# A change to a kernel

A Trainium2 kernel in Tile for eight cores. Each change is traced through the code before it is run; then its result is given, and at the end why.

## The inputs

From the reference program:

~~~python
D_MODEL = 1024
BATCH = 1
SEQ = 512
DEPTH = 1
HEAD_DIM = 64
NORM_EPS = 1e-6
RWKV_HEADS = 8
RWKV_WIDTH = RWKV_HEADS * HEAD_DIM
LORA_DECAY = 64
LORA_AAA = 64
LORA_GATE = 128
RWKV_COLS = 3 * RWKV_WIDTH + LORA_DECAY + LORA_AAA + LORA_GATE
RWKV_SPLITS = (RWKV_WIDTH, 2 * RWKV_WIDTH, 3 * RWKV_WIDTH,
               3 * RWKV_WIDTH + LORA_DECAY, 3 * RWKV_WIDTH + LORA_DECAY + LORA_AAA)
RWKV_GN_EPS = 64e-5
CONV_WIDTH = 512
CONV_K = 3
CONV_COLS = 3 * CONV_WIDTH
ATTN_GROUPS = ((128, 1), (512, 4), (2048, 16))
HEADS_PER_GROUP = 4
ATTN_HEADS = HEADS_PER_GROUP * len(ATTN_GROUPS)
ATTN_WIDTH = ATTN_HEADS * HEAD_DIM
ATTN_COLS = 3 * ATTN_WIDTH
ATTN_OUT_WIDTH = HEADS_PER_GROUP * HEAD_DIM
ALIBI_MAX_EXP = 8.0
N_BRANCH = 3
GATE_COLS = N_BRANCH * D_MODEL
IN_COLS = RWKV_COLS + CONV_COLS + ATTN_COLS + GATE_COLS
IN_SPLITS = (RWKV_COLS, RWKV_COLS + CONV_COLS, RWKV_COLS + CONV_COLS + ATTN_COLS)
D_FF = ((8 * D_MODEL + 767) // 768) * 256
~~~

The reference program's inputs, by name, type and shape, before any split over the cores:

~~~text
x: bfloat16 [1, 512, 1024]
norm_mix_pre: bfloat16 [1, 1024]
norm_mix_post: bfloat16 [1, 1024]
norm_ffn_pre: bfloat16 [1, 1024]
norm_ffn_post: bfloat16 [1, 1024]
w_in: bfloat16 [1, 1024, 8704]
rwkv_mu: bfloat16 [1, 1792]
rwkv_w0: bfloat16 [1, 512]
rwkv_w_up: bfloat16 [1, 64, 512]
rwkv_a0: bfloat16 [1, 512]
rwkv_a_up: bfloat16 [1, 64, 512]
rwkv_g_up: bfloat16 [1, 128, 512]
rwkv_k_k: bfloat16 [1, 512]
rwkv_k_a: bfloat16 [1, 512]
rwkv_r_k: bfloat16 [1, 8, 64]
rwkv_ln_w: bfloat16 [1, 512]
rwkv_ln_b: bfloat16 [1, 512]
conv_w: bfloat16 [1, 3, 512]
w_branch: bfloat16 [1, 1280, 1024]
w_out: bfloat16 [1, 1024, 1024]
w_ffn_in: bfloat16 [1, 1024, 5632]
w_ffn_out: bfloat16 [1, 2816, 1024]
~~~

## The kernel

This version passes the check below. Parts that the changes do not touch are left out, as marked.

~~~python
import math
import ml_dtypes
import numpy as np
import concourse.bass as bass
from concourse import mybir
from concourse.replica_groups import get_cc_xor_peer_info
BF = mybir.dt.bfloat16
F32 = mybir.dt.float32
ACT = mybir.ActivationFunctionType
OP = mybir.AluOpType
AX = mybir.AxisListType
GROUPS = [list(range(8))]
OFF_CONV, OFF_ATT, OFF_GATE = 1792, 3328, 5632
PAD = 16
def input_shard_spec():
    ax = ("core_a", "core_b", "hbm")
    return {
        "x": (None, ax, None),
        "rwkv_w0": (None, ax),
        "rwkv_a0": (None, ax),
        "rwkv_w_up": (None, None, ax),
        "rwkv_a_up": (None, None, ax),
# ... lines 23 to 31 left out
def _tables():
# ... lines 33 to 45 left out
    same = (r % 32 == c % 32).astype(np.float32)
# ... lines 47 to 55 left out
    for pid in range(8):
        h, j = pid // 2, pid % 2
        qi = np.tile(np.arange(128) * 4.0, 2)
# ... lines 59 to 81 left out
def kernel(tc, ins, outs):
# ... lines 83 to 89 left out
    G, SP = nc.gpsimd, nc.sync
    vp = nc.vector.partition_id()
    jv = nc.vector.snap((vp % 2) * 2)
    NOSYNC = mybir.DependencyInfo(mybir.DependencyClass.NoSync, mybir.DependencyReason.DATA)
    class InOrder:
        def __init__(self, eng):
            self.eng, self.last = eng, None
        def __getattr__(self, name):
            f = getattr(self.eng, name)
            def call(*a, **kw):
                i = f(*a, **kw)
                if self.last is not None:
                    tc.add_manual_dep(i.ins, self.last.ins.name, NOSYNC, reason="issue order")
                self.last = i
                return i
            return call
    V, S, T = InOrder(nc.vector), InOrder(nc.scalar), InOrder(nc.tensor)
    U16 = mybir.dt.uint16
    F32R = mybir.dt.float32r
    SYNC = mybir.DependencyInfo(mybir.DependencyClass.Sync, mybir.DependencyReason.DATA)
# ... lines 110 to 112 left out
    ):
        cur = [sb]
        def mk(shape, dt, name, **kw):
            return cur[0].tile(shape, dt, name=name, **kw)
        def mkp(shape, dt, name, **kw):
            return sb.tile(shape, dt, name=name, **kw)
        def bank(tag, shape=(128, 512), dt=F32, name="pt"):
            return ps.tile(list(shape), dt, name=name, tag=tag, bufs={"A": 4, "B": 2, "C": 2}[tag])
        mm, tr = T.matmul, T.transpose
        pending, extra, owed, held = [], [], [0], set()
        def advance(lst, n=0):
            try:
                return next(lst[n])
            except StopIteration:
                lst.pop(n)
                return 0
# ... lines 129 to 151 left out
        def require(g):
            while g in extra:
                held.discard(extra[0])
                advance(extra)
        def need(g):
            for lst in (pending, extra):
                while g in lst:
                    held.discard(lst[0])
                    advance(lst)
            owed[0] = 0
# ... lines 162 to 166 left out
        NQ = 2
        TQ = 64 // NQ
# ... lines 169 to 197 left out
        def param(n):
            nm = ["rwkv_k_k", "rwkv_k_a", "rwkv_r_k", "rwkv_ln_w", "rwkv_ln_b"][n]
            src = ins[nm][0] if nm == "rwkv_r_k" else ins[nm][:]
            return SP.dma_start(out=prm[:, n, :], in_=src.to_broadcast([128, 64]))
        param(0)
        param(1)
        mhalf = mkp([128, 4], F32, "mhalf")
        G.memset(mhalf[:], -0.5)
        ones_bf = mkp([128, 128], BF, "ones_bf")
        G.memset(ones_bf[:], 1.0)
        ones_f = mkp([128, 128], F32, "ones_f")
        G.memset(ones_f[:], 1.0)
        H = mk([128, 8, PAD + 512], BF, "H")
        G.memset(H[:, :, 0:PAD], 0.0)
        Z = mk([128, 2, PAD + 512], BF, "Z")
        G.memset(Z[:, :, 0:PAD], 0.0)
        junk = mk([64, 1024], BF, "junk")
        ss0 = mk([64, 2], F32, "ss0")
        S.activation(junk[:, 0:512], x_own[:, 0:512], ACT.Square, accum_out=ss0[:, 0:1])
        V.scalar_tensor_tensor(junk[:, 512:1024], x_own[:, 512:1024], 1.0, x_own[:, 512:1024], OP.mult, OP.mult, accum_out=ss0[:, 1:2])
        identf = mkp([64, 64], F32, "identf")
        V.tensor_copy(out=identf[:], in_=ident[0:64, 0:64])
        tp = bank("A", (128, 8, 64), BF)
        for k in range(8):
            tr(tp[:, k], x_own[:, k * 128:(k + 1) * 128], ident[0:64, 0:64])
        gps = bank("A", (128, 32), BF)
        tr(gps[:], gn[:], ident[0:32, 0:32])
        gcol = mkp([128, 32], F32, "gcol")
        def gb(n):
            return gcol[:, n * 8:(n + 1) * 8].unsqueeze(2).to_broadcast([128, 8, 64])
        ssa = mk([64, 1], F32, "ssa")
        V.tensor_tensor(ssa[:], ss0[:, 0:1], ss0[:, 1:2], OP.add)
        ssb0 = mk([64, 1], F32, "ssb0")
        V.tensor_scalar(ssb0[:], ssa[:], 1.0 / 1024, 1e-6, OP.mult, OP.add)
        rs0 = mk([64, 1], F32, "rs0")
        G.tensor_tensor(rs0[:], ssb0[:], mhalf[0:64, 0:1], OP.pow)
        xT = mkp([128, 8, 64], BF, "xT")
        S.copy(xT[:], tp[:])
        V.tensor_copy(out=gcol[:], in_=gps[:])
        xg0 = mk([128, 8, 64], F32, "xg0")
        V.tensor_tensor(xg0[:], tp[:], gb(0), OP.mult)
        def bcast_rows(rr, name):
            dgr = mk([64, 64], F32, name + "_dg")
            V.tensor_scalar(dgr[:], identf[:], rr, None, OP.mult)
            prb = bank("B", (128, 64))
            mm(prb[:], lhsT=ones_f[0:64, :], rhs=dgr[:], start=True, stop=True)
            return prb
        rb0 = bcast_rows(rs0[:], "n0")
        h_own = mk([128, 8, 64], BF, "h_own")
        V.tensor_tensor(h_own[:], xg0[:], rb0[:].unsqueeze(1).to_broadcast([128, 8, 64]), OP.mult)
        with tc.collective(replica_groups=GROUPS, shared_outs=[H[:, :, PAD:]], sems=1) as cc:
            (rv,) = cc.sems
# ... lines 250 to 252 left out
        for n in range(2):
            for k in range(8):
                mm(zl[:, n], lhsT=w_lora[:, k, n * 128:(n + 1) * 128], rhs=h_own[:, k], start=n == 0 and k == 0, stop=n == 1 and k == 7)
        z_own = mk([128, 2, 64], BF, "z_own")
        S.copy(z_own[:], zl[:])
        with tc.collective(replica_groups=GROUPS, shared_outs=[Z[:, :, PAD:]], sems=1, stream="z") as cc:
            (rv,) = cc.sems
            inc = cc.remote_dma_broadcast_einops(Z[:, :, PAD:], z_own[:], remote_sem=rv, repeat="R p n t -> S p n (R t)")
            cc.wait_inc(rv, inc, acquire=[Z[:, :, PAD:]])
        def warm(n):
            pw = bank("A")
            for _ in range(n):
                mm(pw[:, 0:128], lhsT=ones_bf[:], rhs=ones_bf[:], start=True, stop=True, skip_group_check=True)
        warm(48)
        gsq = mkp([128, 8, 3], BF, "gsq")
        V.tensor_copy(out=gsq[:, :, 0], in_=ones_bf[:, 0:8])
        gsf = mkp([128, 8], F32, "gsf")
        V.tensor_tensor(gsf[:], gcol[:, 8:16], gcol[:, 8:16], OP.mult)
        V.tensor_copy(out=gsq[:, :, 1], in_=gsf[:])
        V.tensor_tensor(gsq[:, :, 2], gsf[:], gsq[:, :, 1], OP.subtract)
        g12 = mkp([128, 8], F32, "g12")
        V.tensor_tensor(g12[:], gcol[:, 8:16], gcol[:, 16:24], OP.mult)
        xsq = mk([128, 8, 64], BF, "xsq")
        G.tensor_tensor(xsq[:], xT[:], xT[:], OP.mult)
        xg = mkp([128, 8, 64], F32, "xg")
        G.tensor_tensor(xg[:], xT[:], gb(2), OP.mult)
        xg1 = mkp([128, 8, 64], F32, "xg1")
        G.tensor_tensor(xg1[:], xT[:], gb(1), OP.mult)
        sA = mkp([TQ, NQ], F32, "sA")
        mu_f = mk([128, 2], F32, "mu_f")
        V.tensor_copy(out=mu_f[:], in_=mu_c[:])
        omu = mk([128, 2], F32, "omu")
        V.tensor_scalar(omu[:], mu_f[:], -1.0, 1.0, OP.mult, OP.add)
        wr_f = w_rkv[:].rearrange("p k n c -> p k (n c)")
        for q in range(2):
            ks = slice(q * 4, q * 4 + 4)
            V.tensor_tensor(w2[:, ks], wr_f[:, ks], mu_b[:].rearrange("p n c -> p (n c)").unsqueeze(1).to_broadcast([128, 4, 192]), OP.mult)
            V.tensor_tensor(wr_f[:, ks], wr_f[:, ks], w2[:, ks], OP.subtract)
        seen = mk([128, 1], BF, "seen")
        seen_i = V.tensor_copy(out=seen[:], in_=H[:, 0, PAD:PAD + 1])
        def late(out_, in_):
            d = SP.dma_start(out=out_, in_=in_)
            tc.add_manual_dep(d.ins, seen_i.ins.name, SYNC, reason="behind the gather")
        def cols(off, n):
            return w_in[0, :, bass.ds(off, n)].rearrange("(k p) c -> p k c", p=128)
        late(cbf[:, 4:10], d_cbf[:, 4:10])
        w_xk = mk([128, 8, 2, 64], BF, "w_xk")
        late(w_xk[:, :, 0], cols(pid * 64 + (OFF_CONV + 1024), 64))
        late(w_xk[:, :, 1], cols(hd * 64 + (OFF_ATT + 768), 64))
        for n in range(2, 5):
            param(n)
        w_conv = mk([128, 8, 2, 64], BF, "w_conv")
        for s, sec in enumerate([1, 0]):
            late(w_conv[:, :, s, :], cols(pid * 64 + (OFF_CONV + sec * 512), 64))
        g_up = mk([128, 64], BF, "g_up")
        SP.dma_start(out=g_up[:], in_=ins["rwkv_g_up"][0])
# ... lines 309 to 323 left out
        for n in (0, 2):
            late(w_gate[:, :, n, :], cols(pid * 128 + (OFF_GATE + n * 1024), 128))
        x_tok = mkp([128, NQ, 256], BF, "x_tok")
        for j in range(4):
            late(x_tok[j * TQ:(j + 1) * TQ], x[0, :, j * 256:(j + 1) * 256].rearrange("(q t) c -> t q c", q=NQ))
        same = mkp([128, 128], F32, "same")
        late(same[:], d_cf[:, 386:514])
        w_br = mkp([128, 10, 1024], BF, "w_br")
        late(w_br[:, 4:10], ins["w_branch"][0, 512:1280].rearrange("(k p) c -> p k c", p=128))
        late(w_br[:, 0:4], ins["w_branch"][0, 0:512].rearrange("(k p) c -> p k c", p=128))
        w_o = mkp([128, 8, 1024], BF, "w_o")
        late(w_o[:], ins["w_out"][0].rearrange("(k p) c -> p k c", p=128))
        def Hc(k, c, sh=0):
            return H[:, k, PAD - sh + c * 128:PAD - sh + (c + 1) * 128]
        def mb(m, n=2):
            return m.unsqueeze(1).to_broadcast([128, n, 128])
        def bc(ap, n=2):
            return ap.unsqueeze(1).to_broadcast([128, n, 64])
        def bc2(ap):
            return ap.unsqueeze(2).to_broadcast([128, 2, 64])
        tts = [[mk([128, 2, 2, 128], BF, f"tt{n}_{c}") for c in range(2)] for n in range(2)]
        lts = [mk([128, 2, 128], BF, f"lt{c}") for c in range(2)]
# ... lines 346 to 349 left out
        def hs_(k):
            return hsel[:, k].rearrange("p a b -> p (a b)")
        xcs = mk([64, 512], F32, "xcs")
        vat = mk([128, 8, 64], BF, "vat")
# ... lines 354 to 356 left out
        yc_r = mk([64, 8, 32], BF, "yc_r")
        gtr = [mkp([128, 8, 64], BF, f"gtr{n}") for n in range(3)]
        def a2a(dst, src, pat, name):
            with tc.collective(replica_groups=GROUPS, shared_outs=[dst[:]], sems=1, stream=name) as cc:
                (rv,) = cc.sems
                inc = cc.remote_dma_broadcast_einops(dst[:], src[:], remote_sem=rv, rearrange=pat)
                cc.wait_inc(rv, inc, acquire=[dst[:]])
        def g_x():
            px = bank("A")
            for k in range(8):
                mm(px[:], lhsT=w_xk[:, k].rearrange("p a b -> p (a b)"), rhs=H[:, k, PAD:], start=k == 0, stop=k == 7)
                yield 512
            yield None
            S.copy(k0[0:64], px[64:128])
            S.copy(xcs[:], px[0:64])
# ... lines 372 to 389 left out
        def g_v():
            pv = bank("A", (128, 8, 64))
            for c in range(4):
                for k in range(8):
                    mm(pv[:, c], lhsT=Hc(k, c), rhs=w_att[:, k, 5], start=(c == 0 and k == 0), stop=False)
                    yield 64
            for pp in range(2):
                for k in range(8):
                    mm(pv[:, 4 + 2 * pp:6 + 2 * pp], lhsT=hsel[:, k, pp], rhs=w_att[:, k, 6:8], start=False, stop=(pp == 1 and k == 7))
                    yield 128
            yield None
            S.copy(vat[:], pv[:])
        pes, dgs, rls = [None, None], [None, None], [None, None]
        def g_score(pp):
# ... lines 404 to 422 left out
            S.activation(pe[:, 0:512], sA[:], ACT.Exp, bias=nm[:, 2:3], accum_out=l_[:, 0:1])
            S.activation(pe[:, 512:768], sB[:, 0:256], ACT.Exp, bias=nm[:, 2:3], accum_out=l_[:, 1:2])
            rls[pp] = l_
        def g_div(pp, wait):
            for _ in range(wait):
                yield True
            yield None
            rl = mk([128, 2], F32, f"rl{pp}")
            V.tensor_tensor(rl[:, 0:1], rls[pp][:, 0:1], rls[pp][:, 1:2], OP.add)
            V.reciprocal(rl[:, 1:2], rl[:, 0:1])
            dgs[pp] = mk([128, 128], BF, f"dg{pp}")
            V.tensor_scalar(dgs[pp][:], ident, rl[:, 1:2], None, OP.mult)
            yield True
        yc_v = yc_s[:].rearrange("p s (w q) -> p s w q", q=2)
        ptss = [None, None]
        def g_pt(pp):
            pts = ptss[pp] = mk([128, 6, 128], BF, f"pts{pp}")
            for lo, hi in ((0, 4), (4, 6)):
                pt_ps = bank("A", (128, 4, 128))
                for n in range(lo, hi):
                    mm(pt_ps[:, n - lo], lhsT=pes[pp][:, n * 128:(n + 1) * 128], rhs=dgs[pp][:], start=n == lo, stop=n == hi - 1)
                if lo == 0:
                    S.copy(pts[:, lo:hi], pt_ps[:, 0:hi - lo])
                else:
                    V.tensor_copy(out=pts[:, lo:hi], in_=pt_ps[:, 0:hi - lo])
                yield 128 * (hi - lo)
        def g_py(pp, wait):
            for _ in range(wait):
                yield True
            require(vs)
            py = bank("A", (64, 128))
            for n in range(6):
                vi = n if n < 4 else 4 + 2 * pp + (n - 4)
                mm(py[:], lhsT=vat[:, vi], rhs=ptss[pp][:, n], start=n == 0, stop=n == 5)
            V.tensor_copy(out=yc_v[:, :, :, pp], in_=py[:].rearrange("p (s w) -> p s w", s=8))
            if pp == 1:
                a2a(yc_r, yc_s, "R p S t -> S p R t", "yc")
            yield 768
# ... lines 461 to 472 left out
            S.copy(bsb[:], p1[64:128])
            V.tensor_tensor(u[:, 2:514], p1[0:64], xcs[:], OP.mult)
            yield None
            v1 = mk([64, 512], F32, "v1")
            S.activation(v1[:], u[:, 2:514], ACT.Copy, scale=cvw[:, 2:3])
            v2 = xcs
            S.activation(v2[:], u[:, 1:513], ACT.Copy, scale=cvw[:, 1:2])
            G.tensor_tensor(v1[:], v1[:], v2[:], OP.add)
            yield None
            v3 = v2
            S.activation(v3[:], u[:, 0:512], ACT.Copy, scale=cvw[:, 0:1])
            G.tensor_tensor(v1[:], v1[:], v3[:], OP.add)
            G.tensor_tensor(yb_s[:], v1[:].rearrange("p (s t) -> p s t", s=8),
                            bsb[:].rearrange("p (s t) -> p s t", s=8), OP.mult)
            a2a(yb_r, yb_s, "R p S t -> S p R t", "yb")
        def g_gate(n):
            pg = bank("A")
            for k in range(8):
                mm(pg[:], lhsT=w_gate[:, k, n], rhs=H[:, k, PAD:], start=k == 0, stop=k == 7)
                yield 512
            yield None
            tgt = mk([128, 512], F32, f"tgt{n}", tag="tgt", bufs=2)
            S.activation(tgt[:], pg[:], ACT.Tanh, scale=0.5)
            gts = mk([128, 8, 64], BF, f"gts{n}")
            G.tensor_scalar(gts[:], tgt[:].rearrange("p (s t) -> p s t", s=8), 0.5, 0.5, OP.mult, OP.add)
            a2a(gtr[n], gts, "R p S t -> S p R t", f"gate{n}")
        def g_sq():
            pA = bank("A", (TQ, NQ))
            for q in range(NQ):
                for k in range(8):
                    mm(pA[:, q:q + 1], lhsT=xsq[:, k, q * TQ:(q + 1) * TQ], rhs=gsq[:, k, 0:1],
                       start=q == 0 and k == 0, stop=q == NQ - 1 and k == 7)
            yield 256
            yield None
            V.tensor_copy(out=sA[:], in_=pA[:])
        def part(g, n):
            for _ in range(n):
                x_ = next(g, None)
                yield x_
        lmx = [mk([128, 512], F32, f"lmix{n}") for n in range(2)]
        def shift_mix(n, rows_, dst):
            V.scalar_tensor_tensor(dst, Z[rows_, n, PAD - 1:PAD + 511], mu_f[rows_, n:n + 1], lmx[n][rows_], OP.mult, OP.add)
        late_gate = []
        gsb = mk([128, 4, 64], F32, "gsb")
        def g_g():
            gtm = bank("A", (128, 4, 64))
            for c in range(4):
                mm(gtm[:, c], lhsT=late_gate[0][:, c * 128:(c + 1) * 128], rhs=g_up[:], start=c == 0, stop=c == 3)
            yield 256
            yield None
            S.copy(gsb[:], gtm[:])
        rkvs = mk([128, 4, 192], F32, "rkvs")
        kk0 = mk([128, 4, 64], F32, "kk0")
        kksq = mk([128, 4, 64], F32, "kksq")
        kks = mk([128, 4], F32, "kks")
        kksm = mk([128, 4], F32, "kksm")
        kinv = mk([128, 4], F32, "kinv")
        kp = mk([128, 4, 64], F32, "kp")
        kkn = mk([128, 4, 64], F32, "kkn")
        a_tm = mk([128, 4, 128], BF, "a_tm")
        bkr = mk([128, 3, 4, 64], BF, "bkr")
        v_tm = mk([128, 4, 64], BF, "v_tm")
# ... lines 535 to 537 left out
        def g_rkv(c):
            hf, c2 = c // 2, c % 2
            if c2 == 0:
                prs[hf] = bank("B", (128, 2, 256))
            pr = prs[hf]
            for k in range(8):
                mm(pr[:, c2, 0:192], lhsT=Hc(k, c), rhs=wr_f[:, k], start=(c2 == 0 and k == 0), stop=False)
                yield 192
                mm(pr[:, c2, 0:192], lhsT=Hc(k, c, 1), rhs=w2[:, k], start=False, stop=(c2 == 1 and k == 7))
                yield 192
        def kk_norm(hf):
            h2s = slice(hf * 2, hf * 2 + 2)
            pr = prs[hf]
            V.tensor_tensor(kk0[:, h2s], pr[:, :, 64:128], bc(prm[:, 0]), OP.mult)
            S.activation(kksq[:, h2s], kk0[:, h2s], ACT.Square)
            V.tensor_reduce(kks[:, h2s], kksq[:, h2s], AX.X, OP.add)
            V.tensor_scalar(kksm[:, h2s], kks[:, h2s], 1e-12, None, OP.max)
            G.tensor_tensor(kinv[:, h2s], kksm[:, h2s], mhalf[:, 0:2], OP.pow)
        def kk_scale(hf):
            h2s = slice(hf * 2, hf * 2 + 2)
            S.copy(rkvs[:, h2s], prs[hf][:, :, 0:192])
            V.tensor_tensor(kkn[:, h2s], kk0[:, h2s], bc2(kinv[:, h2s]), OP.mult)
            V.scalar_tensor_tensor(a_tm[:, h2s, 0:64], kkn[:, h2s], -1.0, eie[:, 1, h2s], OP.mult, OP.mult)
            V.tensor_tensor(bkr[:, 0, h2s], kka[:, h2s], kkn[:, h2s], OP.mult)
# ... lines 562 to 565 left out
        lx0 = mk([64, 512], F32, "lx0")
        shift_mix(0, slice(0, 64), lx0[:])
        S.activation(lwa[0:64], lx0[:], ACT.Tanh)
        shift_mix(0, slice(64, 128), lwa[64:128])
        S.activation(lmx[1][:], Z[:, 1, PAD:], ACT.Copy, scale=omu[:, 1:2])
        lx1 = lmx[0]
# ... lines 572 to 577 left out
        for c in range(4):
            mm(za_ps[:, c], lhsT=ones_bf[0:1, :], rhs=za0[:], start=c == 0, stop=False)
        for c in range(4):
            mm(za_ps[:, c], lhsT=lwa[:, c * 128:(c + 1) * 128], rhs=w_za[:], start=False, stop=c == 3)
        tz = mk([128, 4, 128], F32, "tz", tag="tgt", bufs=2)
        S.activation(tz[:], za_ps[:], ACT.Tanh, scale=0.5)
# ... lines 584 to 606 left out
        def z_mul(lv, hf):
            zs = mk([128, 2, 128], BF, f"zs{lv}_{hf}", tag=f"zs{hf}", bufs=2)
            V.tensor_tensor(zs[:], zcs[hf][:], mb(cbf[:, 3]), OP.mult)
            return zs
        def gram_t(hf):
            h2s = slice(hf * 2, hf * 2 + 2)
            pab = bank("A", (64, 2, 2, 128), BF)
            for c2 in range(2):
                tr(pab[:, 0, c2], a_tm[:, hf * 2 + c2, 0:64], ident)
                tr(pab[:, 1, c2], bkr[:, 0, hf * 2 + c2], ident)
            V.tensor_copy(out=cm[:, 0:2, h2s], in_=pab[:])
        def gram_l(hf):
            zcs[hf] = bank("C", (128, 2, 128))
            for c2 in range(2):
                c = hf * 2 + c2
                mm(zcs[hf][:, c2], lhsT=cm[:, 0, c], rhs=cm[:, 1, c], start=c2 == 0, stop=c2 == 1)
            plts[hf] = bank("A", (128, 2, 128))
            for c2 in range(2):
                c = hf * 2 + c2
                mm(plts[hf][:, c2], lhsT=cm[:, 1, c], rhs=cm[:, 0, c], start=c2 == 0, stop=c2 == 1)
# ... lines 627 to 634 left out
        def g_kr():
            yield True
            G.tensor_scalar(kan[:], kan[:], 1.0, None, OP.add)
            G.tensor_tensor(kp[:], kan[:], rkvs[:, :, 64:128], OP.mult)
            G.tensor_tensor(bkr[:, 1], kp[:], eni[:], OP.mult)
            G.tensor_tensor(bkr[:, 2], rkvs[:, :, 0:64], eie[:, 0], OP.mult)
            yield None
            V.tensor_reduce(vsum[:], rkvs[:, :, 128:192], AX.X, OP.add)
            vmean = mk([128, 4], F32, "vmean")
            V.tensor_scalar(vmean[:], vsum[:], 1.0 / 64, None, OP.mult)
            G.tensor_tensor(v_tm[:], rkvs[:, :, 128:192], vmean[:].unsqueeze(2).to_broadcast([128, 4, 64]), OP.subtract)
            for _ in range(4):
                yield True
            pkr = bank("A", (64, 2, 4, 128), BF)
            for c in range(4):
# ... lines 650 to 654 left out
            V.tensor_copy(out=cm[:, 3], in_=pkr[:, 1])
            yield True
        mpq = mk([128, 3, 4, 128], BF, "mpq")
        def g_mpq():
            for n, (li, ri, msk) in enumerate([(2, 0, sut), (1, 3, sui), (2, 3, sui)]):
                pm = bank("A", (128, 4, 128))
                for c in range(4):
                    mm(pm[:, c], lhsT=cm[:, li, c], rhs=cm[:, ri, c], start=c == 0, stop=c == 3)
                    yield 128
                yield None
                V.tensor_tensor(mpq[:, n], pm[:], mb(msk, 4), OP.mult)
        def g_mv():
            yield True
            pmv = bank("A", (128, 4, 64))
            for c in range(4):
                mm(pmv[:, c], lhsT=mpq[:, 0, c], rhs=v_tm[:, c], start=c == 0, stop=c == 3)
            yield 256
            yield None
            S.copy(a_tm[:, :, 64:128], pmv[:])
        w_g, w_mv = g_g(), g_mv()
        gates = [g_gate(n) for n in range(3)]
        yt = mkp([128, 10, 64], BF, "yt")
        mixed = [mkp([128, 8, 64], F32, f"mixed{n}") for n in range(2)]
        mix01 = mkp([128, 8, 64], BF, "mix01")
        mix2 = mkp([128, 8, 64], BF, "mix2")
        pos = []
        def to_yt(dst, src):
            for b in range(2):
                V.tensor_copy(out=dst[b * 64:(b + 1) * 64], in_=src[:, b::2])
        def g_branch(pbk, k0_, k1_):
            for m in range(8):
                for k in range(k0_, k1_):
                    mm(pbk[:, m], lhsT=w_br[:, k, m * 128:(m + 1) * 128], rhs=yt[:, k],
                       start=(m == 0 and k == k0_), stop=(m == 7 and k == k1_ - 1))
                    yield 64
        def g_project(src, first, last):
            if first:
                pos.append(bank("B", (128, 8, 64)))
            for k in range(8):
                for m in range(8):
                    mm(pos[0][:, m], lhsT=w_o[:, k, m * 128:(m + 1) * 128], rhs=src[:, k],
                       start=(first and m == 0 and k == 0), stop=(last and m == 7 and k == 7))
                    yield 64
        def g_mix():
            for _ in range(3):
                yield True
            require(gates[0])
            pb1 = bank("A", (128, 8, 64))
            yield from g_branch(pb1, 4, 8)
            to_yt(yt[:, 0:4], ya_r)
            yield None
            V.tensor_tensor(mixed[1][:], pb1[:], gtr[1][:], OP.mult)
            pb0 = bank("A", (128, 8, 64))
            yield from g_branch(pb0, 0, 4)
            yield None
            for q in range(2):
                ms = slice(q * 4, q * 4 + 4)
                V.tensor_tensor(mixed[0][:, ms], pb0[:, ms], gtr[0][:, ms], OP.mult)
                V.tensor_tensor(mix01[:, ms], mixed[0][:, ms], mixed[1][:, ms], OP.add)
        kr, mpqs = g_kr(), g_mpq()
        pending += [kr, mpqs, w_mv, w_g]
        gx, qk, vs = g_x(), g_qk(), g_v()
        conv = g_conv()
        extra += [gx, conv, qk, gates[1], gates[0], vs, g_sq(), gates[2]]
        owed[0] = 0
        tps = [None] * 2
        zz = [None] * 2
        def levels(hf):
            V.tensor_tensor(lms[0][hf][:], plts[hf][:].unsqueeze(1).to_broadcast([128, 2, 2, 128]),
                            cbf[:, 4:6].unsqueeze(2).to_broadcast([128, 2, 2, 128]), OP.mult)
            S.copy(lts[hf][:], plts[hf][:])
            for n in range(1, 3):
                G.tensor_tensor(lms[n][hf][:], lts[hf][:].unsqueeze(1).to_broadcast([128, 2, 2, 128]),
                                cbf[:, 4 + 2 * n:6 + 2 * n].unsqueeze(2).to_broadcast([128, 2, 2, 128]), OP.mult)
        def z_step(hf, lv):
            zc = bank("C", (128, 2, 128))
            for c2 in range(2):
                tcur = tts[(lv + 1) % 2][hf][:, c2]
                mm(zc[:, c2], lhsT=lms[(lv - 1) // 2][hf][:, (lv - 1) % 2, c2], rhs=tcur[:, 0], start=c2 == 0, stop=c2 == 1)
            zz[hf] = mk([128, 2, 128], BF, f"zs{lv}_{hf}", tag=f"zs{hf}", bufs=2)
            if hf == 0:
                S.copy(zz[hf][:], zc[:])
            else:
                V.tensor_copy(out=zz[hf][:], in_=zc[:])
        def u_step(hf, lv):
            dst = tts[lv % 2]
            for c2 in range(2):
                told = tts[(lv + 1) % 2][hf][:, c2, 1] if lv else ident
                if lv < 6:
                    mm(tps[hf][:, c2, 0], lhsT=told, rhs=zz[hf][:, c2], start=False, stop=False, skip_group_check=True)
                mm(tps[hf][:, c2, 1], lhsT=zz[hf][:, c2], rhs=told, start=False, stop=c2 == 1, skip_group_check=True)
            lo = 0 if lv < 6 else 1
            if hf == 0:
                S.copy(dst[hf][:, :, lo:2], tps[hf][:, :, lo:2])
            else:
                V.tensor_copy(out=dst[hf][:, :, lo:2], in_=tps[hf][:, :, lo:2])
        def t_init(hf):
            tps[hf] = bank("B", (128, 2, 2, 128))
            mm(tps[hf][:].rearrange("p c n s -> p (c n) s"), lhsT=ident, rhs=ident.unsqueeze(1).to_broadcast([128, 4, 128]),
               start=True, stop=False, skip_group_check=True)
        gram_l(0)
        zz[0] = z_mul(0, 0)
# ... lines 757 to 801 left out
        def solve(hf):
            xps = bank("B", (128, 2, 128))
            for c2 in range(2):
                mm(xps[:, c2], lhsT=tfin[hf][:, c2, 1], rhs=a_tm[:, hf * 2 + c2], start=c2 == 0, stop=c2 == 1)
            V.tensor_copy(out=wu[:, hf * 2:hf * 2 + 2], in_=xps[:])
        def state(c):
            hp = bank("B", (64, 64))
            mm(hp[:], lhsT=bkr[:, 1, c], rhs=v_tm[:, c], start=True, stop=False)
            mm(hp[:], lhsT=bkr[:, 0, c], rhs=wu[:, c, 64:128], start=False, stop=c == 0)
            if c:
                mm(hp[:], lhsT=gt[:, c - 1], rhs=st[:, c - 1], start=False, stop=True)
            V.tensor_scalar(st[:, c], hp[:], fsc[:, c:c + 1], None, OP.mult)
        def carry(cg, cfs):
            g_ps = bank("A", (64, 64))
            mm(g_ps[:], lhsT=ident[0:64, 0:64], rhs=ident[0:64, 0:64], start=True, stop=False)
            mm(g_ps[:], lhsT=wu[:, cg, 0:64], rhs=bkr[:, 0, cg], start=False, stop=True)
            S.copy(gt[:, cg - 1], g_ps[:])
            f_ps = bank("A", (64, len(cfs), 128))
            for n, c in enumerate(cfs):
                mm(f_ps[:, n], lhsT=ident[0:64, 0:64], rhs=cm[:, 3, c], start=n == 0, stop=False)
                mm(f_ps[:, n], lhsT=wu[:, c, 0:64], rhs=mpq[:, 1, c], start=False, stop=n == len(cfs) - 1)
            S.copy(ft[:, cfs[0] - 1:cfs[-1]], f_ps[:])
        def y_inner(hf):
            yps = ypss[hf] = bank("A", (128, 2, 64))
            for c2 in range(2):
                mm(yps[:, c2], lhsT=mpq[:, 2, hf * 2 + c2], rhs=v_tm[:, hf * 2 + c2], start=c2 == 0, stop=False)
            for c2 in range(2):
                mm(yps[:, c2], lhsT=mpq[:, 1, hf * 2 + c2], rhs=wu[:, hf * 2 + c2, 64:128], start=False, stop=False)
        def y_outer(c, stop):
            mm(ypss[c // 2][:, c % 2], lhsT=ft[:, c - 1], rhs=st[:, c - 1], start=False, stop=stop)
        def y_norm(hf):
            h2s = slice(hf * 2, hf * 2 + 2)
            S.activation(ysq[:, h2s], ypss[hf][:], ACT.Square)
            V.tensor_reduce(yvar[:, h2s], ysq[:, h2s], AX.X, OP.add)
            V.tensor_scalar(yvt[:, h2s], yvar[:, h2s], 1.0 / 64, 64e-5, OP.mult, OP.add)
            V.tensor_tensor(yl[:, h2s], ypss[hf][:], lng[:, h2s], OP.mult)
            G.tensor_tensor(yrs[:, h2s], yvt[:, h2s], mhalf[:, 0:2], OP.pow)
        def y_out(hf):
            h2s = slice(hf * 2, hf * 2 + 2)
            V.tensor_tensor(yn[:, h2s], yl[:, h2s], bc2(yrs[:, h2s]), OP.mult)
            V.tensor_tensor(ya_tm[:, h2s], yn[:, h2s], bong[:, h2s], OP.add)
        def y_t(hf):
            pya = bank("B", (64, 256), BF)
            for c2 in range(2):
                tr(pya[:, c2 * 128:(c2 + 1) * 128], ya_tm[:, hf * 2 + c2], ident)
            V.tensor_copy(out=ya_s[:, hf * 4:hf * 4 + 4], in_=pya[:].rearrange("p (s t) -> p s t", s=4))
# ... lines 848 to 852 left out
        bs = mk([128, 4], F32, "bs")
        V.tensor_reduce(bs[:], b2[:], AX.X, OP.add)
        b3 = mk([128, 4, 64], F32, "b3", tag="bb", bufs=2)
        G.tensor_tensor(b3[:], rkvs[:, :, 128:192], bs[:].unsqueeze(2).to_broadcast([128, 4, 64]), OP.mult)
        b4 = mk([128, 4, 64], F32, "b4", tag="bb", bufs=2)
        G.tensor_tensor(b4[:], b3[:], bc(prm[:, 4], 4), OP.add)
# ... lines 859 to 873 left out
        solve(1)
        y_outer(1, True)
        fill(900, 0)
        y_norm(0)
# ... lines 878 to 880 left out
        state(2)
        y_outer(2, False)
        y_out(0)
        fill(900, 0)
        y_outer(3, True)
        y_t(0)
        fill(700, 0)
        y_norm(1)
        require(conv)
        pending += [g_score(0), g_score(1), g_div(0, 3), g_pt(0), g_div(1, 0), g_pt(1), g_py(0, 1), g_py(1, 0)]
        fill(1400, 2)
        y_out(1)
        fill(1400, 2)
        fill(1200, 2)
        y_t(1)
        ya_r = mk([64, 8, 64], BF, "ya_r")
        a2a(ya_r, ya_s, "R p S t -> S p R t", "ya")
        to_yt(yt[:, 4:8], yb_r)
        extra.append(g_mix())
        while pending or extra:
            fill(1200, 3)
        print("SHORT", short)
        for b in range(2):
            for j in range(2):
                src = yc_r[:].rearrange("p (h b j) (w q) -> p h b j w q", b=2, j=2, q=2)
                dst = yt[b * 64:(b + 1) * 64, 8:10].rearrange("p h (w j q) -> p h w j q", j=2, q=2)
                V.tensor_copy(out=dst[:, :, :, j], in_=src[:, :, b, j])
        pb2 = bank("A", (128, 8, 64))
        for _ in g_branch(pb2, 8, 10):
            pass
        V.tensor_tensor(mix2[:], pb2[:], gtr[2][:], OP.mult)
        for _ in g_project(mix01, True, False):
            pass
        po = pos[0]
        for _ in g_project(mix2, False, True):
            pass
        p1_cm.__exit__(None, None, None)
        p2_cm = tc.sbuf_pool(name="p2", bufs=1, reuse_waits="tile")
        cur[0] = p2_cm.__enter__()
        w_f1 = mk([128, 8, 704], BF, "w_f1")
        for n in range(2):
            SP.dma_start(out=w_f1[:, :, n * 352:(n + 1) * 352],
                         in_=ins["w_ffn_in"][0, :, bass.ds(pid * 352 + n * 2816, 352)].rearrange("(k p) c -> p k c", p=128))
        w_f2 = mk([128, 3, 1024], BF, "w_f2")
        SP.dma_start(out=w_f2[:, 0:2], in_=ins["w_ffn_out"][0, 0:256, :].rearrange("(k p) c -> p k c", p=128))
        SP.dma_start(out=w_f2[0:96, 2], in_=ins["w_ffn_out"][0, 256:352, :])
        def colsum(dst, src, w):
            n = w.shape[2]
            for q in range(NQ):
                for k in range(8):
                    mm(dst[:, q, 0:n], lhsT=src[:, k, q * TQ:(q + 1) * TQ], rhs=w[:, k],
                       start=q == 0 and k == 0, stop=q == NQ - 1 and k == 7)
        def small(name, n=NQ):
            return mk([TQ, n], F32, name)
        def bcast(rr, name):
            prb = bank("C", (128, 64))
            dgr = mk([TQ, NQ, TQ], F32, name + "_dg")
            for q in range(NQ):
                V.tensor_scalar(dgr[:, q], identf[0:TQ, 0:TQ], rr[:, q:q + 1], None, OP.mult)
            for q in range(NQ):
                mm(prb[:, q * TQ:(q + 1) * TQ], lhsT=ones_f[0:TQ, :], rhs=dgr[:, q], start=q == 0, stop=q == NQ - 1)
            return prb
        def tqs(q):
            return slice(q * TQ, (q + 1) * TQ)
        def tb(ap):
            return ap.unsqueeze(1).to_broadcast([128, 8, ap.shape[1]])
        xog = mk([128, 8, 64], BF, "xog")
        osq = mk([128, 8, 64], BF, "osq")
        S.activation(osq[:], po[:], ACT.Square)
        V.tensor_tensor(xog[:], po[:], xg1[:], OP.mult)
        pS = bank("A", (TQ, NQ, 4))
        warm(9)
        colsum(pS, osq, gsq[:])
        pB = bank("A", (TQ, NQ, 4))
        colsum(pB, xog, gsq[:, :, 0:1])
        s1 = small("s1")
        V.tensor_scalar(s1[:], pS[:, :, 0], 1.0 / 1024, 1e-6, OP.mult, OP.add)
        r1 = small("r1")
        G.tensor_tensor(r1[:], s1[:], mhalf[0:TQ, 0:NQ], OP.pow)
        ogg = mk([128, 8, 64], F32, "ogg")
        V.tensor_tensor(ogg[:], po[:], g12[:].unsqueeze(2).to_broadcast([128, 8, 64]), OP.mult)
        sC = small("sC")
        V.tensor_reduce(sC[:], pS[:, :, 1:3], AX.X, OP.add)
        sB = small("sB")
        V.tensor_scalar(sB[:], pB[:, :, 0], 2.0, None, OP.mult)
        warm(17)
        rb1 = bcast(r1[:], "n1")
        t2 = [small(f"t2{i}") for i in range(5)]
        V.tensor_tensor(t2[0][:], sC[:], r1[:], OP.mult)
        V.tensor_tensor(t2[1][:], t2[0][:], sB[:], OP.add)
        V.tensor_tensor(t2[2][:], t2[1][:], r1[:], OP.mult)
        V.tensor_tensor(t2[3][:], t2[2][:], sA[:], OP.add)
        V.tensor_scalar(t2[4][:], t2[3][:], 1.0 / 1024, 1e-6, OP.mult, OP.add)
        r2 = small("r2")
        G.tensor_tensor(r2[:], t2[4][:], mhalf[0:TQ, 0:NQ], OP.pow)
        hh = [mk([128, 8, TQ], F32, f"hh{q}") for q in range(NQ)]
        hh2 = [mk([128, 8, TQ], F32, f"hhx{q}") for q in range(NQ)]
        h2 = [mk([128, 8, TQ], BF, f"h2_{q}") for q in range(NQ)]
        H2 = [mk([128, 8, 8, TQ], BF, f"H2_{q}") for q in range(NQ)]
        def pre(q):
            V.tensor_tensor(hh[q][:], ogg[:, :, tqs(q)], tb(rb1[:, tqs(q)]), OP.mult)
            V.tensor_tensor(hh2[q][:], hh[q][:], xg[:, :, tqs(q)], OP.add)
        pre(0)
        warm(24)
        rb2 = bcast(r2[:], "n2")
        for q in range(NQ):
            if q:
                pre(q)
            V.tensor_tensor(h2[q][:], hh2[q][:], tb(rb2[:, tqs(q)]), OP.mult)
            with tc.collective(replica_groups=GROUPS, shared_outs=[H2[q][:]], sems=1, stream=f"h2{q}") as cc:
                (rv,) = cc.sems
                inc = cc.remote_dma_broadcast_einops(H2[q][:], h2[q][:], remote_sem=rv, repeat="R p k t -> S p R k t")
                cc.wait_inc(rv, inc, acquire=[H2[q][:]])
        warm(50)
        og = mk([128, 8, 64], BF, "og")
        V.tensor_tensor(og[:], po[:], gb(1), OP.mult)
        pr1 = bank("C", (128, NQ))
        mm(pr1[:], lhsT=same[0:TQ, :], rhs=r1[:], start=True, stop=True)
        r1w = mk([128, NQ], F32, "r1w")
        V.tensor_copy(out=r1w[:], in_=pr1[:])
        rows = [128, 128, 96]
        acts = [mk([128, 3, 8, TQ], BF, f"act{q}") for q in range(NQ)]
        x1 = mk([128, NQ, 256], BF, "x1")
        def ffn_in(q):
            for m in range(3):
                n = rows[m]
                pf = bank("A", (128, 2, 8, TQ))
                for gu in range(2):
                    for k in range(8):
                        mm(pf[0:n, gu], lhsT=w_f1[:, k, gu * 352 + m * 128:gu * 352 + m * 128 + n], rhs=H2[q][:, :, k],
                           start=gu == 0 and k == 0, stop=gu == 1 and k == 7)
                th = mk([128, 8, TQ], F32, f"th{q}{m}", tag="th", bufs=2)
                S.activation(th[0:n], pf[0:n, 0], ACT.Tanh, scale=0.5)
                sg = mk([128, 8, TQ], F32, f"sg{q}{m}", tag="sg", bufs=2)
                V.scalar_tensor_tensor(sg[0:n], th[0:n], 1.0, pf[0:n, 0], OP.add, OP.mult)
                V.scalar_tensor_tensor(acts[q][0:n, m], sg[0:n], 0.5, pf[0:n, 1], OP.mult, OP.mult)
        def to_tokens(dst, src):
            for k in range(8):
                j = k // 2
                mm(dst[j * TQ:(j + 1) * TQ, k % 2], lhsT=src[:, k], rhs=ident, start=k % 2 == 0, stop=k % 2 == 1)
        def residual(q):
            pt_ = bank("C", (128, 2, 128))
            to_tokens(pt_, og[:, :, tqs(q)])
            V.scalar_tensor_tensor(x1[:, q], pt_[:].rearrange("p a b -> p (a b)"), r1w[:, q:q + 1], x_tok[:, q], OP.mult, OP.add)
        frs = [None] * NQ
        def ffn_out(q):
            fo = mk([128, 8, 8, TQ], BF, f"fo{q}")
            for mp in range(4):
                pfo = bank("AB"[mp % 2], (128, 2, 8, TQ))
                for mi in range(2):
                    m = mp * 2 + mi
                    for k in range(3):
                        mm(pfo[:, mi], lhsT=w_f2[0:rows[k], k, m * 128:(m + 1) * 128], rhs=acts[q][0:rows[k], k],
                           start=mi == 0 and k == 0, stop=mi == 1 and k == 2)
                dst = fo[:, :, mp * 2:mp * 2 + 2].rearrange("p s m t -> p m s t")
                if mp % 2 == 0:
                    S.copy(dst, pfo[:])
                else:
                    V.tensor_copy(out=dst, in_=pfo[:])
            frs[q] = mk([128, 8, 8, TQ], BF, f"fr{q}")
            a2a(frs[q], fo, "R p S m t -> S p R m t", f"fo{q}")
# ... lines 1042 to 1044 left out
        def reduce(q):
# ... lines 1046 to 1048 left out
            sq = mk([128, 8, TQ], BF, f"fsq{q}")
            S.activation(sq[:], pz[:], ACT.Square)
            fg = mk([128, 8, TQ], BF, f"fg{q}")
            V.tensor_tensor(fg[:], pz[:], gcol[:, 24:32].unsqueeze(2).to_broadcast([128, 8, TQ]), OP.mult)
            pN = bank("A", (TQ, 1))
            for k in range(8):
                mm(pN[:], lhsT=sq[:, k], rhs=ones_bf[:, 0:1], start=k == 0, stop=k == 7)
            s3 = mk([TQ, 1], F32, f"s3{q}")
            V.tensor_scalar(s3[:], pN[:], 1.0 / 1024, 1e-6, OP.mult, OP.add)
            r3 = mk([TQ, 1], F32, f"r3{q}")
            G.tensor_tensor(r3[:], s3[:], mhalf[0:TQ, 0:1], OP.pow)
            fts[q] = bank("B", (128, 2, 128))
            to_tokens(fts[q], fg)
            r3s[q] = bank("C", (128, 1))
            mm(r3s[q][:], lhsT=same[0:TQ, :], rhs=r3[:], start=True, stop=True)
        def finish(q):
            xo = mk([128, 256], BF, f"xo{q}")
            V.scalar_tensor_tensor(xo[:], fts[q][:].rearrange("p a b -> p (a b)"), r3s[q][:], x1[:, q], OP.mult, OP.add)
            XO = XOs[q]
            with tc.collective(replica_groups=GROUPS, shared_outs=[XO[:]], sems=1, stream=f"xo{q}") as cc:
                (rv,) = cc.sems
                engines = [mybir.EngineType.Pool, mybir.EngineType.SP] + [mybir.EngineType.Activation] * q
                for arm in tc.SwitchCoreId(engines):
                    r = arm.logical % 8
                    first = arm.logical - r
                    def to_first(n):
                        return get_cc_xor_peer_info(first + n, n, node_id_4=arm.node_id_4)
# ... lines 1076 to 1097 left out
~~~

## The check

Each version is built for the chip and then run in the instruction-level simulator with its race detector on. The run must end, and the outputs must be finite and agree with the reference within bounds. A version can fail by a data race, a semaphore race, a deadlock, NaN or inf, wrong values, a read of memory that it has not written, or a refusal by the build. The simulator fills memory that was never written with NaN and refuses most reads of bytes that still belong to an earlier tile. Tile gives a tile its slot at its first write; tiles of one tag take their slots in the order in which the code first writes them, while other ready work may be reordered; a deadlock over slots is found when the kernel is built. The race detector takes semaphore waits and drains, with what follows from them, as order. Queue order serves between TensorE's matmuls and transposes, except in the row-tile case below; on another engine it does not order a compute instruction's write after an earlier compute instruction's read, whatever the distance. It also counts as data races, when nothing orders them, two engines on one PSUM bank and 32-partition quadrant, reads included; two matmuls from different row tiles of one tiling mode into one bank and quadrant; and two Pool instructions in which different Q7 cores both read or both write the same 16 partitions, the cores being counted from each operand's start partition. A wait on an engine's compute instruction covers its earlier compute instructions. Most reads of SBUF or PSUM bytes last written under another tensor's name are refused, padding included.

## Change 1, to the kernel above

~~~diff
--- before.py
+++ after.py
@@ -278,7 +278,9 @@
         G.tensor_tensor(xg[:], xT[:], gb(2), OP.mult)
         xg1 = mkp([128, 8, 64], F32, "xg1")
         G.tensor_tensor(xg1[:], xT[:], gb(1), OP.mult)
-        sA = mkp([TQ, NQ], F32, "sA")
+        sA = mkp([64, 1], F32, "sA")
+        ident32 = mkp([64, 64], F32, "ident32")
+        V.tensor_scalar(ident32[:], identf[:], 32.0, None, OP.mult)
         mu_f = mk([128, 2], F32, "mu_f")
         V.tensor_copy(out=mu_f[:], in_=mu_c[:])
         omu = mk([128, 2], F32, "omu")
@@ -497,14 +499,12 @@
             G.tensor_scalar(gts[:], tgt[:].rearrange("p (s t) -> p s t", s=8), 0.5, 0.5, OP.mult, OP.add)
             a2a(gtr[n], gts, "R p S t -> S p R t", f"gate{n}")
         def g_sq():
-            pA = bank("A", (TQ, NQ))
-            for q in range(NQ):
-                for k in range(8):
-                    mm(pA[:, q:q + 1], lhsT=xsq[:, k, q * TQ:(q + 1) * TQ], rhs=gsq[:, k, 0:1],
-                       start=q == 0 and k == 0, stop=q == NQ - 1 and k == 7)
+            pA = bank("A", (64, 1))
+            for k in range(8):
+                mm(pA[:], lhsT=xsq[:, k], rhs=ones_bf[:, 0:1], start=k == 0, stop=k == 7)
             yield 256
             yield None
-            V.tensor_copy(out=sA[:], in_=pA[:])
+            V.tensor_scalar(sA[:], pA[:], 1024e-6, None, OP.add)
         def part(g, n):
             for _ in range(n):
                 x_ = next(g, None)
@@ -689,12 +689,12 @@
                     yield 64
         def g_project(src, first, last):
             if first:
-                pos.append(bank("B", (128, 8, 64)))
-            for k in range(8):
-                for m in range(8):
-                    mm(pos[0][:, m], lhsT=w_o[:, k, m * 128:(m + 1) * 128], rhs=src[:, k],
-                       start=(first and m == 0 and k == 0), stop=(last and m == 7 and k == 7))
-                    yield 64
+                pos.extend(bank("B", (128, 4, 64)) for _ in range(2))
+            order = [(m, k) for m in range(8) for k in range(8)] if last else [(m, k) for k in range(8) for m in range(8)]
+            for m, k in order:
+                mm(pos[m // 4][:, m % 4], lhsT=w_o[:, k, m * 128:(m + 1) * 128], rhs=src[:, k],
+                   start=(first and m % 4 == 0 and k == 0), stop=(last and m % 4 == 3 and k == 7))
+                yield 64
         def g_mix():
             for _ in range(3):
                 yield True
@@ -906,14 +906,27 @@
                 dst = yt[b * 64:(b + 1) * 64, 8:10].rearrange("p h (w j q) -> p h w j q", j=2, q=2)
                 V.tensor_copy(out=dst[:, :, :, j], in_=src[:, :, b, j])
         pb2 = bank("A", (128, 8, 64))
+        part01 = g_project(mix01, True, False)
+        for _ in range(32):
+            next(part01)
         for _ in g_branch(pb2, 8, 10):
             pass
         V.tensor_tensor(mix2[:], pb2[:], gtr[2][:], OP.mult)
-        for _ in g_project(mix01, True, False):
+        for _ in part01:
             pass
-        po = pos[0]
-        for _ in g_project(mix2, False, True):
+        xog = mkp([128, 8, 64], BF, "xog")
+        osq = mkp([128, 8, 64], BF, "osq")
+        part2 = g_project(mix2, False, True)
+        for _ in range(32):
+            next(part2)
+        def squares(n):
+            ks = slice(n * 4, n * 4 + 4)
+            S.activation(osq[:, ks], pos[n][:], ACT.Square)
+            V.tensor_tensor(xog[:, ks], pos[n][:], xg1[:, ks], OP.mult)
+        squares(0)
+        for _ in part2:
             pass
+        squares(1)
         p1_cm.__exit__(None, None, None)
         p2_cm = tc.sbuf_pool(name="p2", bufs=1, reuse_waits="tile")
         cur[0] = p2_cm.__enter__()
@@ -924,55 +937,48 @@
         w_f2 = mk([128, 3, 1024], BF, "w_f2")
         SP.dma_start(out=w_f2[:, 0:2], in_=ins["w_ffn_out"][0, 0:256, :].rearrange("(k p) c -> p k c", p=128))
         SP.dma_start(out=w_f2[0:96, 2], in_=ins["w_ffn_out"][0, 256:352, :])
-        def colsum(dst, src, w):
-            n = w.shape[2]
-            for q in range(NQ):
-                for k in range(8):
-                    mm(dst[:, q, 0:n], lhsT=src[:, k, q * TQ:(q + 1) * TQ], rhs=w[:, k],
-                       start=q == 0 and k == 0, stop=q == NQ - 1 and k == 7)
-        def small(name, n=NQ):
-            return mk([TQ, n], F32, name)
-        def bcast(rr, name):
+        def colsum(dst, src, w, ks):
+            for k in ks:
+                mm(dst[:], lhsT=src[:, k], rhs=w[:, k], start=k == 0, stop=k == 7)
+        def small(name):
+            return mk([64, 1], F32, name)
+        def bcast(rr, idt, name):
             prb = bank("C", (128, 64))
-            dgr = mk([TQ, NQ, TQ], F32, name + "_dg")
-            for q in range(NQ):
-                V.tensor_scalar(dgr[:, q], identf[0:TQ, 0:TQ], rr[:, q:q + 1], None, OP.mult)
-            for q in range(NQ):
-                mm(prb[:, q * TQ:(q + 1) * TQ], lhsT=ones_f[0:TQ, :], rhs=dgr[:, q], start=q == 0, stop=q == NQ - 1)
+            dgr = mk([64, 64], F32, name + "_dg")
+            V.tensor_scalar(dgr[:], idt[:], rr, None, OP.mult)
+            mm(prb[:], lhsT=ones_f[0:64, :], rhs=dgr[:], start=True, stop=True)
             return prb
         def tqs(q):
             return slice(q * TQ, (q + 1) * TQ)
         def tb(ap):
             return ap.unsqueeze(1).to_broadcast([128, 8, ap.shape[1]])
-        xog = mk([128, 8, 64], BF, "xog")
-        osq = mk([128, 8, 64], BF, "osq")
-        S.activation(osq[:], po[:], ACT.Square)
-        V.tensor_tensor(xog[:], po[:], xg1[:], OP.mult)
-        pS = bank("A", (TQ, NQ, 4))
-        warm(9)
-        colsum(pS, osq, gsq[:])
-        pB = bank("A", (TQ, NQ, 4))
-        colsum(pB, xog, gsq[:, :, 0:1])
+        pS = bank("A", (64, 3))
+        pB = bank("A", (64, 1))
+        colsum(pS, osq, gsq[:], range(0, 4))
+        colsum(pB, xog, gsq[:, :, 0:1], range(0, 4))
+        warm(8)
+        colsum(pS, osq, gsq[:], range(4, 8))
         s1 = small("s1")
-        V.tensor_scalar(s1[:], pS[:, :, 0], 1.0 / 1024, 1e-6, OP.mult, OP.add)
+        V.tensor_scalar(s1[:], pS[:, 0:1], 1.0 / 1024, 1e-6, OP.mult, OP.add)
         r1 = small("r1")
-        G.tensor_tensor(r1[:], s1[:], mhalf[0:TQ, 0:NQ], OP.pow)
+        G.tensor_tensor(r1[:], s1[:], mhalf[0:64, 0:1], OP.pow)
+        colsum(pB, xog, gsq[:, :, 0:1], range(4, 8))
+        sC = small("sC")
+        V.tensor_reduce(sC[:], pS[:, 1:3], AX.X, OP.add)
+        sB = small("sB")
+        V.tensor_scalar(sB[:], pB[:], 2.0, None, OP.mult)
         ogg = mk([128, 8, 64], F32, "ogg")
-        V.tensor_tensor(ogg[:], po[:], g12[:].unsqueeze(2).to_broadcast([128, 8, 64]), OP.mult)
-        sC = small("sC")
-        V.tensor_reduce(sC[:], pS[:, :, 1:3], AX.X, OP.add)
-        sB = small("sB")
-        V.tensor_scalar(sB[:], pB[:, :, 0], 2.0, None, OP.mult)
-        warm(17)
-        rb1 = bcast(r1[:], "n1")
-        t2 = [small(f"t2{i}") for i in range(5)]
-        V.tensor_tensor(t2[0][:], sC[:], r1[:], OP.mult)
-        V.tensor_tensor(t2[1][:], t2[0][:], sB[:], OP.add)
-        V.tensor_tensor(t2[2][:], t2[1][:], r1[:], OP.mult)
-        V.tensor_tensor(t2[3][:], t2[2][:], sA[:], OP.add)
-        V.tensor_scalar(t2[4][:], t2[3][:], 1.0 / 1024, 1e-6, OP.mult, OP.add)
+        for n in range(2):
+            ks = slice(n * 4, n * 4 + 4)
+            V.tensor_tensor(ogg[:, ks], pos[n][:], g12[:, ks].unsqueeze(2).to_broadcast([128, 4, 64]), OP.mult)
+        warm(10)
+        rb1 = bcast(r1[:], identf, "n1")
+        u1 = small("u1")
+        V.scalar_tensor_tensor(u1[:], sC[:], r1[:], sB[:], OP.mult, OP.add)
+        u2 = small("u2")
+        V.scalar_tensor_tensor(u2[:], u1[:], r1[:], sA[:], OP.mult, OP.add)
         r2 = small("r2")
-        G.tensor_tensor(r2[:], t2[4][:], mhalf[0:TQ, 0:NQ], OP.pow)
+        G.tensor_tensor(r2[:], u2[:], mhalf[0:64, 0:1], OP.pow)
         hh = [mk([128, 8, TQ], F32, f"hh{q}") for q in range(NQ)]
         hh2 = [mk([128, 8, TQ], F32, f"hhx{q}") for q in range(NQ)]
         h2 = [mk([128, 8, TQ], BF, f"h2_{q}") for q in range(NQ)]
@@ -981,8 +987,8 @@
             V.tensor_tensor(hh[q][:], ogg[:, :, tqs(q)], tb(rb1[:, tqs(q)]), OP.mult)
             V.tensor_tensor(hh2[q][:], hh[q][:], xg[:, :, tqs(q)], OP.add)
         pre(0)
-        warm(24)
-        rb2 = bcast(r2[:], "n2")
+        warm(10)
+        rb2 = bcast(r2[:], ident32, "n2")
         for q in range(NQ):
             if q:
                 pre(q)
@@ -991,11 +997,14 @@
                 (rv,) = cc.sems
                 inc = cc.remote_dma_broadcast_einops(H2[q][:], h2[q][:], remote_sem=rv, repeat="R p k t -> S p R k t")
                 cc.wait_inc(rv, inc, acquire=[H2[q][:]])
-        warm(50)
+        warm(56)
         og = mk([128, 8, 64], BF, "og")
-        V.tensor_tensor(og[:], po[:], gb(1), OP.mult)
+        for n in range(2):
+            ks = slice(n * 4, n * 4 + 4)
+            V.tensor_tensor(og[:, ks], pos[n][:], gcol[:, 8 + n * 4:12 + n * 4].unsqueeze(2).to_broadcast([128, 4, 64]), OP.mult)
         pr1 = bank("C", (128, NQ))
-        mm(pr1[:], lhsT=same[0:TQ, :], rhs=r1[:], start=True, stop=True)
+        for q in range(NQ):
+            mm(pr1[:, q:q + 1], lhsT=same[tqs(q), :], rhs=r1[tqs(q), :], start=q == 0, stop=q == NQ - 1)
         r1w = mk([128, NQ], F32, "r1w")
         V.tensor_copy(out=r1w[:], in_=pr1[:])
         rows = [128, 128, 96]
~~~

### Trace

1. The hunks, in order.
 - (a) `sA` becomes [64, 1]; a new [64, 64] F32 `ident32` is written by V.
 - (b) `g_sq`: one (64, 1) tag-A bank, eight matmuls, then `V.tensor_scalar` adding 1024e-6.
 - (c) `g_project`: `pos` becomes two tag-B tiles (128, 4, 64); the last pass runs m-major.
 - (d) The tail of the branch phase: `part01` and `part2` split at 32; `xog` and `osq` move to pool `sb`; `squares(n)` is added.
 - (e) `colsum`, `small`, `bcast`, `pS`, `pB`, `s1`, `r1`, `sB`, `sC`, `ogg`, `u1`, `u2`, `r2` are re-shaped to 64 partitions by 1.
 - (f) `rb2` uses `ident32`; warm counts change.
 - (g) `og` is written in two halves; `pr1` is written by two matmuls on 32-partition slices of `same` and `r1`.

2. Hunks a and b. `ident32` reads `identf`, which V wrote earlier as a full [64, 64] tile. In `g_sq`, `lhsT=xsq[:, k]` is [128, 64] and `rhs` is [128, 1], so `pA` is [64, 1], with start at k=0 and stop at k=7. V may read PSUM, and it writes F32 SBUF. `gsq[:, :, 0]` was a copy of ones, so `ones_bf[:, 0:1]` gives the same sum. `g_sq` is drained by `while pending or extra`, before `u2` reads `sA`. `g_score` also uses a name `sA`; its defining lines are left out, and nothing is concluded from them.

3. Hunk c, accumulation flags. First pass, k-major: (k=0, m=0) starts bank 0 and (k=0, m=4) starts bank 1. m=1 to 3 and 5 to 7 find cleared bits and overwrite. At k=1 all add. Middle trip k=4, m=5: `pos[1][:, 1]`, start False, adds. Last pass, m-major: m=0 runs k=0..7, and the stops fall at (3, 7) and (7, 7). Each tile is 4*64*4 = 1024 bytes, inside one 2 KiB bank. Does `next` 32 times finish bank 0? The yield follows each matmul, so 32 trips cover m=0..3 with all k. Bank 0 is complete before `squares(0)`, and the remaining 32 trips touch only bank 1.

4. Hunk c, tag-B slots. Two slots are now both held from the first `part01` trips until `og`. Could any B tile be first written between them? `pb2`, `pS`, `pB` and the warm banks are tag A; `bcast` and `pr1` are tag C. The next printed B uses are in `ffn_out` (`"AB"[mp % 2]`) and `fts`, whose first writes follow the `og` reads in code. Of the earlier B tiles, `y_t`'s `pya` are read by V copies issued before. No slot cycle shows.

5. Hunk d, the engine queues. T: 32 of `part01`, `g_branch` into `pb2`, rest of `part01`, then `part2`, which reads `mix2`. V: `mix2` needs only `pb2`, then `xog` half 0, then half 1. S: the `osq` halves. T never waits for something V holds behind it. ACT and V both read `pos[n]`; Tile serializes two engines on one bank of a tensor. T's writes to `pos[1]` beside reads of `pos[0]` are in different banks. `xog` and `osq` sit in `sb`, so closing p1 does not free them. The pool total cannot be formed from the printed lines; the growth is about 2.3 KB per partition.

6. Hunk e, sums. `pS` gets [64, 3] from `osq[:, k]` (64 columns) and `gsq[:, k]` (3 columns); trips k=0..3 run, then warm, then 4..7. `pB` is interleaved in another bank. The warm bank is a third A tile; with four slots, and `pb2` read by `mix2`, which `part2` already awaited, a slot is free. `s1` reads `pS[:, 0:1]` after k=7; `pB`'s matmuls then run in a different bank.

7. Hunks e and f, arithmetic. `u2 = (sC*r1 + sB)*r1 + sA`, with `sA` = sum of squares + 1024e-6. So `u2` = 1024*(mean + 1e-6), and its power -0.5 is the wanted value over 32. `ident32` carries the 32. The old `t2` chain gives the same result. Each scalar operand is [64, 1] F32 beside [64, 1] tensors starting at partition 0. `dgr` [64, 64] and `ones_f[0:64]` form a K=64 matmul, as `bcast_rows` does.

8. Tag-C slots in hunks f and g. `rb1`, `rb2`, `pr1` are three tiles on two slots. `pr1` takes `rb1`'s slot after `pre(1)`, a V instruction that waits on nothing T issues later. No deadlock.

9. Hunk g, `og`. `gcol[:, 8:12]` and `gcol[:, 12:16]` match `gb(1)` split at 4, and `pos[0]`, `pos[1]` supply the halves. Correct.

10. Hunk g, `pr1`. The line is `mm(pr1[:, q:q + 1], lhsT=same[tqs(q), :], rhs=r1[tqs(q), :], start=q == 0, stop=q == NQ - 1)`, with TQ = 32.
 - q=0: operands on partitions 0..31, row tile 0, output 128 partitions, column 0.
 - q=1: operands on partitions 32..63, row tile 32, output the same 128 partitions, column 1.
 - Values: `same[r, c]` is 1 where r%32 == c%32, so column q is `r1[q*32 + c%32]`, which is wanted. q=1 finds its bits cleared by q=0's start and overwrites. `same` was loaded in full.
 - Legality: start partition 32 is an allowed row position.

11. Are the two writes of step 10 ordered? Both go to one bank, all four quadrants, with K=32 in the same tiling mode, from different row tiles. The Trainium skill, on PSUM, states that different row tiles may not access one bank at the same time and that software must synchronise them; it measured collisions, and silently wrong sums at 1-2 columns. The inputs `r1` and `same` are ready for both together, and no other engine's instruction comes between. `InOrder` adds only a NoSync edge, which is queue order. Tile gives two TensorE instructions queue order only, and queue order does not serve across row tiles. The old line used `same[0:TQ, :]` once, in row tile 0, so it had no such pair. Nothing closes this suspicion.

12. Other row-tile pairs in the change. `bcast` and `pS`/`pB` each use row position 0 throughout; `squares` is not T work. Only `pr1` is affected.

13. Weighing. The arithmetic, slots and queues hold, and the `sb` growth is unresolved but small. The `pr1` pair is unordered on every schedule: two adjacent matmuls from row tiles 0 and 32 into one bank and all its quadrants. The forecast is a data race at `pr1`.

Verdict before the run: it fails with a data race (chance of passing: 5 in 100).

### Result

The version failed with a data race.

~~~text
concourse.bass_interp.WorkerRaceCondition: Worker process crashed during simulation: 1 (exit code 1), 2 (exit code 1), 3 (exit code 1), 4 (exit code 1), 5 (exit code 1), 6 (exit code 1), 7 (exit code 1), 8 (exit code 1)
Worker 1 raised bass_rust.PsumBankConflict: PSUM bank conflict (core 0): PE WRITE(pt_1507) and the earlier PE WRITE(pt_1507) both use PSUM bank 6, partitions 0-31, and nothing orders them: the earlier instruction is PE instruction #1546 and engine PE is only synchronized with PE instructions through #1433. PSUM collision: two Tensor Engine matmuls from different row tiles (stationary operands at SBUF partitions 0 and 32, tiling mode 32x128) write the same PSUM bank quadrant (partitions 0-127 and 0-127) without ordering. The PE array runs different row tiles of one tiling mode concurrently; on  [cut]
Prior Instruction I-1508 :  PE Matmult wait:S[DVE_88]>=133 out=[dt.float32@pt_1507_set:[[2, 128], [1, 1]]] in=[dt.float32@r1_1374_set:[[1, 32], [1, 1]], dt.float32@same_329_set:[[128, 32], [1, 128]]] start_tensor_calc=True stop_tensor_calc=False tile_size=(32, 128) tile_position=(0, 0)  layer=timed_kernel
Current Instruction I-1509 :  PE Matmult out=[dt.float32@pt_1507_set+1:[[2, 128], [1, 1]]] in=[dt.float32@r1_1374_set+32:[[1, 32], [1, 1]], dt.float32@same_329_set+4096:[[128, 32], [1, 128]]] start_tensor_calc=False stop_tensor_calc=True tile_size=(32, 128) tile_position=(32, 0)  update:S[PE_88]+=2 layer=timed_kernel
Prior Instruction Traceback:
File "kernel.py", line 1007, in kernel
mm(pr1[:, q:q + 1], lhsT=same[tqs(q), :], rhs=r1[tqs(q), :], start=q == 0, stop=q == NQ - 1)
File "kernel.py", line 100, in call
i = f(*a, **kw)
~~~

## Trying a fix

Step 11 found it. I-1508 and I-1509 are the `pr1` matmuls for q=0 and q=1, at tile positions (0, 0) and (32, 0), both writing `pt_1507` in bank 6 over partitions 0-127. PE is synchronized only through #1433, before #1546. One 64-row matmul removes the pair.

~~~diff
--- before.py
+++ after.py
@@ -1003,7 +1003,10 @@
             ks = slice(n * 4, n * 4 + 4)
             V.tensor_tensor(og[:, ks], pos[n][:], gcol[:, 8 + n * 4:12 + n * 4].unsqueeze(2).to_broadcast([128, 4, 64]), OP.mult)
+        r1z = mk([64, NQ], F32, "r1z")
+        G.memset(r1z[:], 0.0)
+        for q in range(NQ):
+            V.tensor_copy(out=r1z[tqs(q), q:q + 1], in_=r1[tqs(q), :])
         pr1 = bank("C", (128, NQ))
-        for q in range(NQ):
-            mm(pr1[:, q:q + 1], lhsT=same[tqs(q), :], rhs=r1[tqs(q), :], start=q == 0, stop=q == NQ - 1)
+        mm(pr1[:], lhsT=same[0:64, :], rhs=r1z[:], start=True, stop=True)
         r1w = mk([128, NQ], F32, "r1w")
         V.tensor_copy(out=r1w[:], in_=pr1[:])
~~~

One matmul on partitions 0 to 63 leaves no second row tile. Column q of `r1z` holds `r1` only on its own 32 partitions and zero elsewhere, so the sum over `same[0:64, :]` is still `r1[q*32 + c%32]`. Tile orders the memset, the copies and the matmul. `r1z` needs 8 bytes per partition before padding, and no new PSUM slot. A fault in the later feed-forward part, hidden by the early stop, is the remaining risk. Chance of passing: 88 in 100.

The patched version passed the check.

The pass confirms that one matmul on 64 partitions removes the pair and that nothing behind it fails; the patched version was not run on a chip. The patch cures the fault, since a single instruction now writes `pr1`. It gives up the direct read of `r1`: a Pool memset and two V copies now come before the matmul. The hunks were not tested alone.

## Why change 1 failed

Different row tiles may not access one PSUM bank at the same time, and software must synchronize them: so says the Trainium skill on PSUM. The check counts two such matmuls of one tiling mode in one bank and quadrant, with nothing to order them, as a data race. Before the change the code issued one `pr1` matmul, on `same[0:TQ, :]`, so no pair existed. The skill measured such collisions on trn2, with silently wrong sums at 1-2 columns, so a chip would be at risk too (not run).

The trace in hindsight. The forecast was right. Step 11 decided it.

Step 8 holds: the other printed tag-C tiles are first written before `rb1` (`zcs`, `zc`) or after `pr1` (`pt_`, `r3s`), so none comes between its three.

Step 1(e) is false in saying that all its tiles become 64 partitions by 1: `pS` is [64, 3], as step 6 has it, and `ogg` stays [128, 8, 64] and is only written in two halves. Step 5 is false in "`mix2` needs only `pb2`": the line also reads `gtr[2]`, which the gate collective fills. The forecast rests on neither.

Step 12, "Only `pr1` is affected", checked only the places it lists; the other matmuls whose operands the change touches also start at partition 0, so it holds.

Step 5's claim about queue order between T and V, and step 4's slots, are supported by the patched version passing. Step 2 rested nothing on the left-out `sA` in `g_score`.

To carry over. When a change slices the contraction partitions of matmuls that write one PSUM tile, note the start partition of each operand slice: in one tiling mode, different starts, such as 0 and 32 here, are different row tiles, and queue order does not protect their shared bank and quadrants. Order them with a wait, give each row tile its own bank, or use one matmul as here.
